# A change to a kernel

A Trainium2 kernel in Tile. Each change is traced through the code before it is run; then its result is given, and at the end why.

## The inputs

From the reference program:

~~~python
D_MODEL = 1024
BATCH = 1
SEQ = 512
DEPTH = 1
NSA_HEADS = 8
NSA_KV_GROUPS = 2
NSA_HEADS_PER_GROUP = NSA_HEADS // NSA_KV_GROUPS
NSA_HEAD_DIM = 64
CMP_BLOCK = 32
CMP_STRIDE = 16
CMP_RATIO = CMP_BLOCK // CMP_STRIDE
CMP_HIDDEN = 256
SLC_BLOCK = 64
SLC_TOPK = 16
WINDOW = 512
Q_BLOCK = 128
GLA_HEADS = 4
GLA_KEY_DIM = 64
GLA_VAL_DIM = 128
GLA_RANK = 16
GLA_TAU = 16.0
GLA_CHUNK = 64
MOE_GROUPS = 4
MOE_EXPERTS_PER_GROUP = 8
MOE_N_EXPERTS = MOE_GROUPS * MOE_EXPERTS_PER_GROUP
MOE_TOPK = 2
MOE_D_FF = 512
ROPE_THETA = 10000.0
EPS = 1e-6
NEG_INF = -1e30
FORCED_SCORE = 1e4
NSA_Q_W = NSA_HEADS * NSA_HEAD_DIM
NSA_KV_W = NSA_KV_GROUPS * NSA_HEAD_DIM
GLA_QK_W = GLA_HEADS * GLA_KEY_DIM
GLA_V_W = GLA_HEADS * GLA_VAL_DIM
IN_SPLITS = (NSA_Q_W,) + (NSA_KV_W,) * 6 + (3 * NSA_HEADS, GLA_QK_W, GLA_QK_W, GLA_V_W, GLA_RANK, GLA_V_W, D_MODEL, D_MODEL)
IN_WIDTH = sum(IN_SPLITS)
kernel_name = "hybrid_nsa_gla_hmoe_block"
~~~

## The kernel

This version passes the check below. Parts that the changes do not touch are left out, as marked.

~~~python
import itertools
import math
from contextlib import ExitStack
import numpy as np
import concourse.bass as bass
import concourse.bacc as bacc
import concourse.tile as tile
from concourse import mybir
from concourse.bass_utils import run_bass_kernel_spmd
F32 = mybir.dt.float32
F32R = mybir.dt.float32r
I32 = mybir.dt.int32
# ... lines 13 to 15 left out
OP = mybir.AluOpType
AX = mybir.AxisListType
PSUM = bass.MemoryType.PSUM
P = 128
T = 512
NT = 4
D = 1024
KD = 8
NE = 32
FF = 512
CAP = 64
EPS = 1e-6
ROOT = D ** -0.5
# ... lines 29 to 39 left out
LEVELS = tuple(range(24, 193, 28))
NSA = (-1, -2, 10, -1, 5, -2, -3, -4, 3, -5, -6, 5, -3, 4, -4, 2, -5, 2, -6, 2, -7, -8, 14, -7, 1, -8, 1,
       -9, -10, 14, -9, 1, -10, 1, -11, -12, 7, -11, 2, -12)
def _w_in_columns():
    r = np.arange
    q = np.concatenate([r(h * 64, h * 64 + 64) for hh in range(4) for h in (hh, hh + 4)])
    chunks = [r(512, 768), r(1304, 1560), r(1560, 1816),
              np.concatenate([r(896, 1024), r(1152, 1280), r(1280, 1304), r(2328, 2344)]),
              r(1816, 2072), r(2072, 2328), r(2344, 2600), r(2600, 2856),
              q[:256], q[256:], np.concatenate([r(768, 896), r(1024, 1152)])]
    chunks += [r(3880 + 256 * i, 4136 + 256 * i) for i in range(4)]
    chunks += [r(2856 + 256 * i, 3112 + 256 * i) for i in range(4)]
# ... lines 52 to 58 stand in the diff
    "M": [("lt", 128), ("wr", 288), ("br", 36), ("i8", 8), ("gffT", 8), ("two", 36)],
}
PK, NPK = {}, {}
for _g, _l in _PACKS.items():
    _o = 0
    for _n, _w in _l:
# ... lines 65 to 67 left out
PK_KEEP = PK["invf"][1]
def _levels():
    return [64, 32, 16, 8, 4, 2, 1]
def build(tc, A, dbg=None):
    nc = tc.nc
    dbg = dbg or {}
    top = ExitStack()
    mm = nc.tensor.matmul
    def pool(name, side, stack=None, **kw):
        return (stack or top).enter_context(tc.tile_pool(name=name, bufs=kw.pop("bufs", 1), side=side,
# ... lines 78 to 83 left out
    nc.sync.dma_start(keep, A["pkE"][:, :PK_KEEP])
    packs = {}
    def cst(n):
        g, o, w = PK[n]
        if g == "E":
            return keep[:, o:o + w] if o < PK_KEEP else packs[g][:, o - PK_KEEP:o - PK_KEEP + w]
        return packs[g][:, o:o + w]
    def load_pack(g, p, tag=None):
        o = PK_KEEP if g == "E" else 0
        packs[g] = p.tile([P, NPK[g] - o], F32, name=tag or "pk" + g)
        nc.sync.dma_start(packs[g], A["pk" + g][:, o:])
# ... lines 95 to 100 left out
    ident = cst("ident")
    E = mybir.EngineType
    Ust = ExitStack()
    upool = pool("upool", "left", Ust)
    Gst = ExitStack()
    gb = pool("decay", "left", Gst)
    r1 = pool("r1", "right")
    wst = pool("wst", "right")
    PSst = ExitStack()
    psz = pool("psz", None, PSst, bufs=2, space=PSUM)
    PS1 = ExitStack()
    psS = pool("psS", None, PS1, bufs=2, space=PSUM)
    psT = pool("psT", None, PS1, bufs=1, space=PSUM)
    psO = pool("psO", None, PS1, bufs=1, space=PSUM)
    uhi = upool.tile([P, KD, T], F32R, name="uhi")
    ulo = upool.tile([P, KD, T], F32R, name="ulo")
    def split(hi, lo, src, lo_engine=nc.vector, gain=None):
        if gain is None:
            nc.scalar.activation(hi, src, AF.Copy)
            lo_engine.tensor_tensor(lo, src, hi.bitcast(F32), op=OP.subtract)
        else:
            nc.scalar.activation(hi, src, AF.Copy, scale=gain)
            nc.vector.scalar_tensor_tensor(lo, src, gain, hi.bitcast(F32), op0=OP.mult, op1=OP.subtract)
    raws = [0]
    def wload(src, K, n, pieces=2, into=None, raws_in=None, gain=None):
        if into:
            hi, lo = (into[0].tile([P, K * n], F32R, name=nm) for nm in into[1:])
        else:
            hi, lo = (wst.tile([P, K * n], F32R, name=nm, bufs=2) for nm in ("whi", "wlo"))
        s = K * n // pieces
        for i in range(pieces):
            c = slice(i * s, (i + 1) * s)
            if raws_in:
                raw = raws_in.tile([P, s], F32, name=f"raw{i}")
            else:
                raw = wst.tile([P, s], F32, name=f"raw{raws[0] % 3}")
# ... lines 137 to 141 left out
    woff = np.cumsum([0] + [1024 * len(c) for c in CHUNKS]).tolist()
    def zload(c, **kw):
        n = len(CHUNKS[c])
        return wload(A["w_in"][woff[c]:woff[c + 1]].rearrange("(p m) -> p m", p=P), KD, n, **kw)
# ... lines 146 to 148 left out
    def z_tok_steps(w, evac, n=256, per=2, into=None):
        hi, lo = w
        for t0 in range(0, NT, per):
            ps = into[t0] if into and t0 in into else psz.tile([P, per, n], F32, name="z")
            for i in range(per):
                ts = slice((t0 + i) * P, (t0 + i + 1) * P)
                for k in range(KD):
                    mm(ps[:, i], uhi[:, k, ts], hi[:, k], start=k == 0, stop=False)
                    mm(ps[:, i], uhi[:, k, ts], lo[:, k], start=False, stop=False)
                    mm(ps[:, i], ulo[:, k, ts], hi[:, k], start=False, stop=k == KD - 1)
                    yield
            evac(t0, ps)
    def z_T_steps(w, half, evac):
        hi, lo = w
        cs = slice(half * P, half * P + P)
        ps = psz.tile([P, T], F32, name="z")
        for k in range(KD):
            mm(ps, hi[:, k, cs], uhi[:, k], start=k == 0, stop=False)
            mm(ps, lo[:, k, cs], uhi[:, k], start=False, stop=False)
            mm(ps, hi[:, k, cs], ulo[:, k], start=False, stop=k == KD - 1)
# ... lines 169 to 173 left out
    R2st = ExitStack()
# ... lines 175 to 196 left out
    for k0, n in FIRST:
        ks = slice(k0, k0 + n)
# ... lines 199 to 219 left out
    for k in range(KD):
        for half in range(2):
            cs = slice(half * P, half * P + P)
# ... lines 223 to 225 left out
    with tc.high_priority(offset=HP):
# ... lines 227 to 246 left out
    tp = psT.tile([P, NT, P], F32, name="T")
    for tt in range(NT):
# ... lines 249 to 277 left out
    cs_ = ep.tile([P, 5, 32], F32, name="cs")
    nc.scalar.activation(sn, ang, AF.Sin)
    nc.scalar.activation(cs_, nn, AF.Sin)
    for tt in range(NT):
# ... lines 282 to 302 left out
    tp = psT.tile([P, NT, P], F32, name="T")
    for tt in range(NT):
# ... lines 305 to 310 left out
        ps = aps[:, hp]
# ... lines 312 to 333 left out
    for half in range(2):
        z_T(w_c1, half, evac_gq)
    X = []
    for kv, half, pe in ((0, 1, "posv"), (1, 0, "posk")):
# ... lines 338 to 352 left out
    with tc.high_priority(offset=HP):
# ... lines 354 to 362 left out
        tp = psT.tile([P, NT, P], F32, name="T")
# ... lines 364 to 371 left out
        vp = psT.tile([P, 64], F32, name="T")
# ... lines 373 to 394 left out
    for half in range(2):
# ... lines 396 to 404 left out
        def f(t0, ps):
            for i in range(2):
                nc.scalar.activation(gvv[:, t0 + i, c0:c0 + 256], ps[:, i], AF.Copy,
                                     scale=rstd[:, t0 + i:t0 + i + 1])
# ... lines 409 to 417 left out
    tp = psT.tile([P, NT, P], F32, name="T")
# ... lines 419 to 456 left out
        ps = psS.tile([P, 8, 2, 64], F32, name="S")
# ... lines 458 to 487 left out
            tp = psT.tile([P, NT, P], F32, name="T")
# ... lines 489 to 494 left out
        def f(t0, ps):
            for i in range(2):
                nc.scalar.activation(Gs[:, t0 + i, c0:c0 + 256], ps[:, i], AF.Copy)
        return f
    def silu_gr(t):
        ts = gp.tile([P, 512], F32, name="tr", bufs=1)
# ... lines 501 to 508 left out
        for half in range(2):
            yield from z_T_steps(w, half, evac)
    def projections():
        todo = [(c, lambda w, e=e: z_tok_steps(w, e)) for c, e in ((4, evac_gv(0)), (5, evac_gv(256)), (6, evac_gr(0)), (7, evac_gr(256)))]
# ... lines 513 to 563 left out
        def f(t, a):
            sp = rp["p"].tile([P, 2, 4, 64], F32R, name="sp", bufs=2)
            a4 = a.rearrange("p (h g) d -> p h g d", g=2)
            nc.scalar.activation(sp[:, :, 0::3], a4, AF.Copy)
            nc.vector.tensor_tensor(sp[:, :, 1:3], a4, sp[:, :, 0::3].bitcast(F32), op=OP.subtract)
            yield
            tp = psT.tile([P, NT, P], F32, name="T")
            s8 = sp.bitcast(F32).rearrange("p h s d -> p (h s d)")
            for j in range(4):
                nc.tensor.transpose(tp[:, j], s8[:, j * P:j * P + P], ident)
            nc.scalar.activation(dst()[:, :, t * P:(t + 1) * P], tp, AF.Copy)
        return f
    def finish_k(t, a):
        ts = slice(t * P, t * P + P)
# ... lines 578 to 582 left out
        tp = psT.tile([P, NT, P], F32, name="T")
# ... lines 584 to 586 left out
        tp = psT.tile([P, NT, P], F32, name="T")
# ... lines 588 to 597 left out
    def ahead_by(n, of=nsa):
# ... lines 599 to 634 left out
    def turned(c):
        tp = psT.tile([P, NT, P], F32, name="T")
        for h in range(4):
            nc.tensor.transpose(tp[:, h], gla[c, "o"][:, h], ident)
        o = oThi[:, :, c * P:c * P + P]
        nc.scalar.activation(o, tp, AF.Copy)
        nc.vector.tensor_tensor(oTlo[:, :, c * P:c * P + P], tp, o.bitcast(F32), op=OP.subtract)
# ... lines 642 to 686 left out
        nc.vector.scalar_tensor_tensor(d, d, 1.0, ps, op0=OP.add, op1=OP.mult)
# ... lines 688 to 694 left out
        nc.vector.scalar_tensor_tensor(d, d, 1.0, ps, op0=OP.add, op1=OP.mult)
# ... lines 696 to 730 left out
        tp = psT.tile([P, NT, P], F32, name="T")
# ... lines 732 to 745 left out
        for tt, br, hp, i, nh, grp in us:
# ... lines 747 to 771 left out
    def transposed(tt, i, nh, pr, grp):
# ... lines 773 to 775 left out
        tp = psT.tile([P, nh * kn, P], F32, name="T")
# ... lines 777 to 780 left out
        if i // nh % 2:
            nc.scalar.activation(dst, tp, AF.Copy)
# ... lines 783 to 791 left out
    def attended(tt):
# ... lines 793 to 796 left out
        nc.scalar.activation(v(oN["hi"]), po_of[tt], AF.Copy)
        nc.vector.tensor_tensor(v(oN["lo"]), po_of[tt], v(oN["hi"]).bitcast(F32), op=OP.subtract)
    ahead_by(16 - FILL0 - (sum(f for f in NSA if f > 0) - 64), gate3)
    fillers = [(lambda i=i: wload(A["w_pg"][i], 4, 512, pieces=4, gain=lambda k: cst("gng")[:, k:k + 1]), lambda w, i=i: proj_steps(w, oThi, oTlo, evac_yb, i))
# ... lines 801 to 803 left out
    def steps():
        yield from gate3
        for i, (_, run) in enumerate(fillers):
            if i + 1 < len(fillers):
                w.append(fillers[i + 1][0]())
            yield from run(w[i])
    todo, done = steps(), [0]
    def fill(upto):
        while done[0] < upto:
            next(todo, None)
            done[0] += 1
    units = []
    for tt in (3, 2, 1, 0):
# ... lines 817 to 821 left out
    first = [n for n, u in enumerate(units) if not n or units[n - 1][0] != u[0]]
# ... lines 823 to 840 left out
    for n, (tt, br, hp, i, nh, grp) in enumerate(units):
        with tc.high_priority(offset=HP):
# ... lines 843 to 845 left out
        with tc.high_priority(offset=HP):
            transposed(tt, i, nh, prs.pop(n), grp)
# ... lines 848 to 854 left out
        if i + nh == 4:
# ... lines 856 to 861 left out
            later.append(fin)
# ... lines 863 to 870 left out
    for i in range(2):
        for _ in proj_steps(wload(A["w_pn"][i], 4, 512), oN["hi"], oN["lo"], evac_ya, i):
# ... lines 873 to 880 left out
    h4 = hpool.tile([P, NT, D], F32, name="h")
    h = [h4[:, t] for t in range(NT)]
    nc.sync.dma_start(h4, A["x"].rearrange("(t p) d -> p t d", p=P))
    W8 = hpool.tile([P, NT, NE // 2, 8], F32R, name="W8")
    val = hpool.tile([P, NT, NE], F32, name="val")
    rstd2 = hpool.tile([P, NT], F32, name="rstd2")
    cint = hpool.tile([P, 1], I32, name="cint")
    wk = pool("work", "right")
    RAst = ExitStack()
    ringA = pool("ring", "right", RAst)
    tiles = [(hpool, f"b{i}", 1, 2) for i in (0, 1)]
    tiles += [(ringA, f"a{i}", 1, 2) for i in (3, 4, 5, 6, 7, 9, 10)] + [(wst, "wlo", 2, 2)] * 2
    EARLY = len(tiles)
    tiles += [(ringA, f"a{i}", 1, 2) for i in range(3)]
# ... lines 895 to 902 stand in the diff
            for k in ks:
                for e in (2 * p, 2 * p + 1):
                    v = A[n][e].rearrange("(p k) f -> p k f", p=P)
                    c = v.shape[1] // 2
                    yield v[:, c * k:c * k + c]
        for p in range(NE // 2):
            yield from rows_of("w_gate", p, range(p > 0, 2))
            yield from rows_of("w_up", p, range(2))
            if p < NE // 2 - 1:
                yield from rows_of("w_gate", p + 1, range(1))
                yield from rows_of("w_down", p, range(2))
        for c0, n in TAIL:
            for e in (NE - 2, NE - 1):
                yield A["w_down"][e].rearrange("(p k) f -> p k f", p=P)[:, :, c0:c0 + n]
    todo = list(pieces())
# ... lines 918 to 923 stand in the diff
        for _ in range(count):
# ... lines 925 to 932 stand in the diff
    def weights():
        taken[0] += 1
        free[0] += 1
        return ready.pop(taken[0] - 1)
    def refill():
        fetch(free[0])
        free[0] = 0
    tokc = wk.tile([P, NT], F32, name="tokc")
    nc.gpsimd.iota(tokc, pattern=[[P, NT]], base=-T, channel_multiplier=1, allow_small_or_imprecise_dtypes=True)
    tokr = wk.tile([P, T], F32, name="tokr")
    nc.gpsimd.iota(tokr, pattern=[[1, T]], base=-T, channel_multiplier=0, allow_small_or_imprecise_dtypes=True)
    for i, f in ((3, 1.0), (7, 0.0)):
        nc.gpsimd.tensor_scalar(W8[:, :, :, i], tokc[:, :, None].to_broadcast([P, NT, NE // 2]), f, 1.0, op0=OP.mult, op1=OP.mult)
    dpool = pool("dram", None, bufs=1, space=bass.MemoryType.DRAM)
    hs = dpool.tile([T, D], F32, name="hs")
    ssq2 = wk.tile([P, NT, 5], F32, name="ssq2")
# ... lines 949 to 953 left out
    vhi = wk.tile([P, 8, P], F32R, name="xb")
    wrs = vhi[:, 4:].rearrange("p a b -> p (a b)")[:, :432].rearrange("p (k n) -> p k n", k=6)
    vhi = vhi[:, :4].rearrange("p (j t) c -> p j t c", j=2)
    vlo = wk.tile([P, 2, 2, P], F32R, name="hdT")
    vT2 = None
    def w_out_done(q, t, ps):
        cq = slice(q * 256, q * 256 + 256)
        d = h[t][:, cq]
        with tc.high_priority(offset=HP):
# ... lines 963 to 966 left out
        with tc.high_priority(offset=HP):
            tp = psT.tile([P, 2, P], F32, name="T")
            for j in range(2):
                nc.tensor.transpose(tp[:, j], d[:, j * P:j * P + P], ident)
            if q < 3:
                hi, lo = (v[:, :, t // 2] for v in (vhi, vlo))
                nc.scalar.activation(hi, tp, AF.Copy)
                nc.vector.tensor_tensor(lo, tp, hi.bitcast(F32), op=OP.subtract)
            else:
                vT = vT2[:, t // 2]
                if t < 2:
                    nc.scalar.activation(vT, tp, AF.Copy)
# ... lines 979 to 987 left out
        for j in range(2):
# ... lines 989 to 994 left out
            else:
                mm(lgs[t], vT[:, j], wr8[:, k], start=False, stop=k == KD - 1, skip_group_check=True)
    loads = ExitStack()
    loads.enter_context(tc.manual_schedule(engines={E.SP}))
    raw_out = []
    for q in range(4):
        w3 = A["w_out"][q].rearrange("p (k n) -> p k n", k=KD)
        if q == 0:
            raw_out.append([wst.tile([P, 4, 256], F32, name=f"raw{i}") for i in (0, 2)])
            for kh in range(2):
                nc.sync.dma_start(raw_out[0][kh], w3[:, 4 * kh:4 * kh + 4])
        else:
            raw = ringA.tile([P, KD, 256], F32, name=f"a{q - 1}")
            nc.sync.dma_start(raw, w3)
            raw_out.append([raw[:, :4], raw[:, 4:]])
    load_pack("M", wst, tag="raw1")
    for i in range(EARLY):
        fetch()
    fetch(2)
    wr8 = cst("wr").rearrange("p (k n) -> p k n", k=KD)
    nc.vector.tensor_tensor(wr8, wr8, cst("gffT")[:, :, None].to_broadcast([P, KD, 36]), op=OP.mult)
    for k, o in enumerate((0, 36)):
        w = wrs[:, :, o:o + 36]
        if k == 0:
# ... lines 1019 to 1029 stand in the diff
    row = lambda i: sm[:, i]
    wide = lambda a, n: a[:, :, None].to_broadcast([P, NT, n])
    tt, red = nc.vector.tensor_tensor, nc.vector.tensor_reduce
    finishing = []
    def advance():
        for g in (finishing[::-1] if q == 3 and kh else list(finishing)):
            if next(g, g) is g:
                finishing.remove(g)
    for q in range(4):
        with tc.manual_schedule(engines={E.PE} if q < 3 else {E.PE, E.Pool}) if True else ExitStack():
            ps2 = [psz.tile([P, 2, 256], F32, name="z") for _ in range(2)]
            for kh in range(2):
                w = wst.tile([P, 2, 4, 256], F32R, name="whi", bufs=2)
# ... lines 1043 to 1045 left out
                for t in (0, 2, 1, 3):
                    ts = slice(t * P, t * P + P)
                    ps = ps2[t // 2][:, t % 2]
                    for k in range(4):
                        mhi, mlo = (m[:, k, ts] for m in Mt[kh])
                        mm(ps, mhi, w[:, 0, k], start=t % 2 == 0 and kh == 0 and k == 0, stop=False, skip_group_check=True)
                        mm(ps, mhi, w[:, 1, k], start=False, stop=False, skip_group_check=True)
# ... lines 1053 to 1059 stand in the diff
                        for tt_ in range(NT):
                            c = tt_ % 2 * 256 + tt_ // 2 * P
                            mm(lgs[tt_], lgTs[:, c:c + P], cst("two")[:72], start=tt_ in (0, 3), stop=False, skip_group_check=True)
                    if kh:
                        finishing.append(w_out_done(q, t, ps))
                        next(finishing[-1])
            while finishing and q == 3:
                advance()
            if q == 3:
                with tc.high_priority(offset=HP):
                    for c in (slice(0, 3), slice(3, 4)):
                        red(row(0)[:, c], ssq2[:, c], axis=AX.X, op=OP.add)
                        nc.gpsimd.tensor_tensor(rstd2[:, c], row(0)[:, c], nhalf[:, c], op=OP.pow)
    ps = psS.tile([P, T], F32, name="S")
# ... lines 1074 to 1077 left out
    tmpr = wk.tile([P, 8, P], F32R, name="xb")
    ltr, onr = tmpr[:, 0], tmpr[:, 1]
    nc.gpsimd.tensor_copy(ltr, cst("lt"))
    nc.gpsimd.tensor_copy(onr, one.to_broadcast([P, P]))
    L = temp(NT, 36)
    for t in range(NT):
        nc.vector.scalar_tensor_tensor(L[:, t], lgs[t], rstd2[:, t:t + 1], cst("br"), op0=OP.mult, op1=OP.add)
    Lg = L[:, :, :4]
    iota = cst("i8")
    def first_max(x, n, m, s1, s2):
        red(m, x, axis=AX.X, op=OP.max)
        tt(s1, x, wide(m, n), op=OP.is_equal)
        nc.vector.scalar_tensor_tensor(s1, s1, -100.0, iota[:, None, :n].to_broadcast([P, NT, n]),
                                       op0=OP.mult, op1=OP.add)
        red(row(1), s1, axis=AX.X, op=OP.min)
        tt(s2, s1, wide(row(1), n), op=OP.is_equal)
# ... lines 1094 to 1098 left out
    gsel = g4[:, 1][:, :, :, None].to_broadcast([P, NT, 4, 8])
# ... lines 1100 to 1108 left out
    tt(e8[:, 2:4], iota[:, None, None].to_broadcast([P, 2, NT, 8]),
       at8[:, :, :2].rearrange("p t c -> p c t")[:, :, :, None].to_broadcast([P, 2, NT, 8]), op=OP.is_equal)
    tt(e8[:, 4], e8[:, 2], e8[:, 3], op=OP.add)
    Sel = tmpr[:, 2].rearrange("p (t g e) -> p t g e", t=NT, g=4)
    over = lambda a: a[:, :, None, :].to_broadcast([P, NT, 4, 8])
# ... lines 1114 to 1116 left out
    rk = psz.tile([P, NT + 1, NE], F32, name="z")
    rkf = rk.rearrange("p t e -> p (t e)")
    mm(rkf[:, :NT * NE], ltr, Sf, start=True, stop=False, skip_group_check=True)
    for t in range(1, NT + 1):
        mm(rkf[:, t * NE:], onr, Sf[:, :(NT + 1 - t) * NE], start=False, stop=t == NT, skip_group_check=True)
# ... lines 1122 to 1125 left out
    tt(row(8), row(7), row(6), op=OP.mult)
# ... lines 1127 to 1134 left out
    for i in range(2):
        for c in range(2):
            nc.gpsimd.tensor_tensor(W8[:, :, :, 4 * i + c].rearrange("p t (g e) -> p t g e", g=4),
                                    parts8[:, i, :, c::2].bitcast(F32)[:, :, None, :].to_broadcast([P, NT, 4, 4]),
                                    g4[:, 1][:, :, :, None].to_broadcast([P, NT, 4, 4]), op=OP.mult)
        nc.gpsimd.tensor_copy(W8[:, :, :, 4 * i + 2], wide(r2[:, i].bitcast(F32), NE // 2))
    slot = cst("slot")
    rows = (slice(0, 64), slice(64, 128))
# ... lines 1143 to 1157 stand in the diff
    nc.vector.tensor_copy(cint, cmax)
    dump("val", val)
    PSst.close()
    PMst = ExitStack()
    pp = pool("psM", None, PMst, space=PSUM)
    while used[0] < SLOTS:
        fetch(1)
# ... lines 1165 to 1197 stand in the diff
        red(s4, tp.rearrange("p i c -> p c i"), axis=AX.X, op=OP.add)
        nc.vector.tensor_copy(cw[:, 1:2], s4[:, 2:3])
        for i in range(2):
            nc.vector.tensor_tensor(cw[rows[i], 0:1], s4[rows[i], i:i + 1], s4[rows[i], 2:3], op=OP.mult)
        idx = None
        if pair > 0:
            idx = wk.tile([P, 1], I32, name="idx", bufs=2)
            nc.vector.tensor_scalar(idx, s4[:, 3:4], float(T), None, op0=OP.add)
        slots[pair] = cw, idx
    def spread(pair):
        nc.vector.tensor_scalar(ohs.rearrange("p t s -> p (t s)"), tokr, slots[pair][0][:, 5:6], None, op0=OP.is_equal)
    def combine(yh, c0):
        cs = slice(c0, c0 + 512)
        for t in range(NT):
            ps = pp.tile([P, 512], F32, name="ccTT"[t], bufs=2)
            for i, y in enumerate(yh):
                mm(ps, ohs[:, t].bitcast(y.dtype), y, start=i == 0, stop=i == len(yh) - 1)
            tt(acc[t][:, cs], acc[t][:, cs], ps, op=OP.add)
    def scaled(y, cw, c0=0):
        hi, lo = (t[:, c0:c0 + y.shape[1]] for t in (yhi, ylo))
        nc.scalar.activation(hi, y, AF.Copy, scale=cw[:, 0:1])
        nc.vector.scalar_tensor_tensor(lo, y, cw[:, 0:1], hi.bitcast(F32), op0=OP.mult, op1=OP.subtract)
        return hi, lo
    oy = wst.tile([P, 2, 512], F32R, name="raw1")
# ... lines 1222 to 1228 stand in the diff
    loads.enter_context(tc.manual_schedule(engines={E.PE}))
    for pair in range(NE // 2):
        last = pair == NE // 2 - 1
        def rest_of(pcw, py, pyh, pair=pair, last=last):
            combine(pyh, 0)
            pyh = scaled(py[:, 512:], pcw)
            yield
            yield
            yield
            combine(pyh, 512)
# ... lines 1239 to 1245 stand in the diff
            if 0 in ks:
                ab[pair, tag] = pp.tile([P, FF], F32, name=tag)
            ps = ab[pair, tag]
            for k in ks:
                if k % 4 == 0:
# ... lines 1251 to 1275 stand in the diff
            cw = slots[pair][0]
            between = rest_of(*before)
            for tag, k in [("g", k) for k in range(4, KD, 2)] + [("u", k) for k in range(0, KD, 2)]:
                up_proj(tag, (k, k + 1))
                next(between, None)
        sl = wk.tile([P, FF], F32, name="pkM")
# ... lines 1282 to 1287 stand in the diff
                pass
            order.close()
        if not last:
            tp = pp.tile([P, 4, P], F32, name="T", bufs=2)
            for j in range(4):
                nc.tensor.transpose(tp[:, j], sl[:, j::4], ident)
            hdT = sl.rearrange("p (j s) -> p j s", j=4)
            nc.vector.tensor_copy(hdT[:, :2], tp[:, :2])
# ... lines 1296 to 1303 stand in the diff
                    w = [weights() for _ in range(2)]
                for half in range(2):
                    hs_ = slice(half * 512, half * 512 + 512)
                    for i in range(2):
                        mm(y[rows[i], hs_], hdT[:, j, rows[i]], w[i][:, j % 2, hs_], start=j == 0, stop=j == 3)
                if j % 2:
                    refill()
                if j == 1 and pair + 2 < NE // 2:
# ... lines 1312 to 1325 stand in the diff
                nc.tensor.transpose(tp, sl[:, j::4], ident)
                if j % 2:
                    nc.scalar.activation(hdT[:, j], tp, AF.Copy)
                else:
                    nc.vector.tensor_copy(hdT[:, j], tp)
            ss3 = wk.tile([P, NT, 3], F32, name="ss3")
            nc.vector.memset(ss3[:, :, 1:2], EPS)
            rs3 = wk.tile([P, 2, NT], F32, name="rs3")
            gh2 = [ringA.tile([P, 2, D], F32, name=n) for n in ("a3", "a4")]
            gh = [gh2[t // 2][:, t % 2] for t in range(NT)]
            def scale_of(t):
                ts = slice(t, t + 1)
                nc.gpsimd.tensor_tensor(rs3[:, 0, ts], rs3[:, 0, ts], ss3[:, t, 2:], op=OP.add)
                nc.gpsimd.tensor_tensor(rs3[:, 1, ts], rs3[:, 0, ts], nhalf[:, ts], op=OP.pow)
                return rs3[:, 1, ts]
            def down(i):
                c0, n = TAIL[i]
                yt = pp.tile([P, n], F32, name="guy"[i])
                w = [weights() for _ in range(2)]
                for j in range(4):
                    for r in range(2):
                        mm(yt[rows[r]], hdT[:, j, rows[r]], w[r][:, j], start=j == 0, stop=j == 3)
                o = slice(c0 % 512, c0 % 512 + n)
                def high():
                    nc.scalar.activation(yhi[:, o], yt, AF.Copy, scale=cw[:, 0:1])
                def low():
                    nc.vector.scalar_tensor_tensor(ylo[:, o], yt, cw[:, 0:1], yhi[:, o].bitcast(F32), op0=OP.mult, op1=OP.subtract)
                return high, low
            def spread_out(i, tags, per):
                c0, n = TAIL[i]
                o = slice(c0 % 512, c0 % 512 + n)
                out = []
                for t in range(NT):
                    if t % per == 0:
                        ps = pp.tile([P, per, n], F32, name=tags[t], **({} if tags[t] in "guy" else dict(bufs=2)))
                    for v, y in enumerate((yhi, ylo)):
                        mm(ps[:, t % per], ohs[:, t].bitcast(y.dtype), y[:, o], start=v == t % per == 0,
                           stop=v == 1 and t % per == per - 1, skip_group_check=True)
                    out.append(ps[:, t % per])
                return out
            def add_of(i, t, ps):
                cs = slice(TAIL[i][0], sum(TAIL[i]))
                tt(acc[t][:, cs], acc[t][:, cs], ps, op=OP.add)
            def square(t, half):
                jk = wk.tile([P, 512], F32, name="pkM")
                nc.scalar.activation(jk, acc[t][:, 512 * half:512 * half + 512], AF.Square, scale=ROOT,
                                     accum_out=ss3[:, t, 2 * half:2 * half + 1])
            def scaled_out(t, r):
                nc.scalar.activation(gh[t][:, :512], gh[t][:, :512], AF.Copy, scale=r)
                nc.vector.scalar_tensor_tensor(gh[t][:, 512:], acc[t][:, 512:], r, gfin[:, 512:], op0=OP.mult, op1=OP.mult)
                nc.sync.dma_start(A["out"][t * P:(t + 1) * P, :], gh[t])
            loads.enter_context(tc.manual_schedule(engines={E.Activation, E.DVE}))
            high, low = down(0)
            high(), low()
            high, low = down(1)
            p0 = spread_out(0, "ccTT", 1)
            high1, low1 = down(2)
            high()
            for t in range(NT):
                add_of(0, t, p0[t])
                nc.gpsimd.tensor_tensor(gh[t][:, :512], acc[t][:, :512], gfin[:, :512], op=OP.mult)
# ... lines 1387 to 1411 left out
    Ost = ExitStack()
    op_ = pool("over", "left", Ost)
    oq = pool("psV", None, Ost, bufs=2, space=PSUM)
    nmax = nc.values_load(cint[0:1, 0:1], min_val=0, max_val=T)
    with tc.If(nmax > CAP):
        wov = op_.tile([P, NT, NE], F32, name="wov")
        w16 = lambda t: t.rearrange("p t (c i) -> p t c i", i=2)
        wf = W8.bitcast(F32)
        wsum = op_.tile([P, NT, NE], F32, name="wsum")
        nc.vector.tensor_tensor(w16(wsum), wf[:, :, :, :2], wf[:, :, :, 4:6], op=OP.add)
        nc.vector.scalar_tensor_tensor(wov, val, CAP - 1000.0, wsum, op0=OP.is_ge, op1=OP.mult)
# ... lines 1423 to 1429 stand in the diff
                tp = oq.tile([P, NT, P], F32, name="a")
                for k in range(4):
                    nc.tensor.transpose(tp[:, k], vf[:, k0 + k], ident)
                nc.vector.tensor_tensor(vT4[k0 // 4][:, :, t * P:t * P + P], tp,
                                        cst("gff8")[:, k0:k0 + 4, None].to_broadcast([P, 4, P]), op=OP.mult)
        with tc.For_i(0, NE) as e:
            W = {}
            for n, k in (("w_gate", KD), ("w_up", KD), ("w_down", 4)):
                W[n] = op_.tile([P, k, 4096 // k], F32, name=n)
                nc.sync.dma_start(W[n], A[n][bass.ds(e, 1)].rearrange("o (p k) f -> p (o k) f", p=P))
# ... lines 1440 to 1442 left out
            for j in range(4):
                a = oq.tile([P, T], F32, name="a")
                b = oq.tile([P, T], F32, name="b")
                for k in range(KD):
                    mm(a, W["w_gate"][:, k, j::4], vT4[k // 4][:, k % 4], start=k == 0, stop=k == KD - 1)
                for k in range(KD):
                    mm(b, W["w_up"][:, k, j::4], vT4[k // 4][:, k % 4], start=k == 0, stop=k == KD - 1)
                nc.scalar.activation(hd4[:, j], a, AF.Silu)
                nc.vector.tensor_tensor(hd4[:, j], hd4[:, j], b, op=OP.mult)
            for t in range(NT):
                for half in range(2):
                    hs = slice(half * 512, half * 512 + 512)
                    a = oq.tile([P, T], F32, name="a")
                    for j in range(4):
                        mm(a, hd4[:, j, t * P:t * P + P], W["w_down"][:, j, hs], start=j == 0, stop=j == 3)
                    nc.vector.scalar_tensor_tensor(acc[t][:, hs], a, wc[:, t:t + 1], acc[t][:, hs], op0=OP.mult, op1=OP.add)
        gh2 = [r1.tile([P, 2, D], F32, name=n) for n in ("s3", "s4")]
        gh = [gh2[t // 2][:, t % 2] for t in range(NT)]
        for t in range(NT):
            nc.vector.tensor_tensor(gh[t], acc[t], gfin, op=OP.mult)
# ... lines 1463 to 1465 left out
            nc.sync.dma_start(A["out"][t * P:(t + 1) * P, :], gh[t])
    Ost.close()
    top.close()
def pack(inputs):
    f = lambda n: np.ascontiguousarray(np.asarray(inputs[n]))
    x = f("x")[0]
    d = {"x": x, "xT": np.ascontiguousarray(x.T.reshape(KD, P, T).transpose(1, 0, 2))}
    w_in = f("w_in")[0]
    d["w_in"] = np.concatenate([np.ascontiguousarray(
        w_in[:, c].reshape(KD, P, len(c)).transpose(1, 0, 2)).reshape(-1) for c in CHUNKS])
    pos = f("positions")[0]
    pi = np.zeros((P, 5), pos.dtype)
    pi[:, :4] = pos.reshape(NT, P).T
    for g in range(2):
        pi[64 + g * 31:64 + g * 31 + 31, 4] = pos[16 * np.arange(31) + 31]
    d["pos"] = pi
    wpn = f("w_proj_nsa")[0].reshape(2, 4, 64, D).transpose(0, 2, 1, 3).reshape(P, 4, D)
    halves = lambda w: np.ascontiguousarray(np.stack([w[:, :, :512], w[:, :, 512:]])).reshape(2, P, -1)
    d["w_pn"] = halves(wpn)
    d["w_pg"] = halves(f("w_proj_gla")[0].reshape(4, P, D).transpose(1, 0, 2))
    wo = f("w_out")[0].reshape(KD, P, 4, 256).transpose(2, 1, 0, 3)
    d["w_out"] = np.ascontiguousarray(wo).reshape(4, P, -1)
    for n in "kv":
        d["w1" + n] = np.ascontiguousarray(f("cmp_w1_" + n)[0].reshape(16, P, 256).transpose(1, 0, 2))
    pk = {g: np.zeros((P, n), np.float32) for g, n in NPK.items()}
    def put(n, a):
        g, o, w = PK[n]
        a = np.asarray(a)
        pk[g][:a.shape[0], o:o + w] = a.reshape(a.shape[0], w)
    put("gmix", f("g_mix")[0].reshape(KD, P).T)
    put("ba", f("gla_b_a")[0].reshape(2, P).T)
    for n in "kv":
        put("pos" + n, f("cmp_pos_" + n)[0].reshape(16, 2, 64).transpose(1, 2, 0).reshape(P, 16))
        put("b2" + n, np.repeat(f("cmp_b2_" + n), P, 0))
        put("w2" + n, f("cmp_w2_" + n)[0].reshape(2, P, 64).transpose(1, 0, 2))
    put("b1", np.repeat(np.stack([f("cmp_b1_v")[0], f("cmp_b1_k")[0]]), 64, 0))
    put("wa2", np.concatenate([f("gla_w_a2")[0]] * 3))
# ... lines 1503 to 1508 stand in the diff
    put("hmask", np.stack([i < 64, i >= 64], 1))
    half = np.arange(32, dtype=np.float32) / np.float32(32)
    inv = (np.float32(1) / np.float32(10000.0) ** half).astype(np.float32)
    put("invf", np.repeat(inv[None], P, 0))
    row = i % 62
    put("rowmask", np.stack([row < 31, row >= 31], 1))
    put("scan", np.repeat((np.arange(T) % P != 0)[None], P, 0))
    n62 = np.arange(62) % 31
    ok = (16 * n62[None, None] + 31) <= (np.arange(NT)[None, :, None] * P + i[:, None, None])
    put("cmpm", np.where(ok, 0.0, BIG).astype(np.float32))
    put("ok0", ok[:, 0])
    cm = np.zeros((P, T), np.float32)
    cm[:, 384:] = np.where(i[None] <= i[:, None], 0.0, BIG)
    put("cm", cm)
    put("gng", f("gla_norm_g")[0].reshape(4, P).T)
    put("lt", i[:, None] < i[None])
    put("slot", np.repeat(np.arange(64)[None] - 1000.0, P, 0))
    put("i8", np.repeat(np.arange(8)[None] * 1.0, P, 0))
    put("two", np.concatenate([np.eye(36)] * 2))
    for g, a in pk.items():
# ... lines 1529 to 1535 stand in the diff
    nc = bacc.Bacc("TRN2", target_bir_lowering=False, num_devices=1,
                   dynamic_dma_scratch_size=1024)
    A = {n[3:]: nc.dram_tensor(n, a.shape, mybir.dt.from_np(a.dtype), kind="ExternalInput").ap()
         for n, a in arrays.items()}
    A["out"] = nc.dram_tensor("out", (T, D), F32, kind="ExternalOutput").ap()
    with tile.TileContext(nc, schedule_with_timeline_sim=True) as tc:
        build(tc, A)
    r = run_bass_kernel_spmd(nc, [arrays], core_ids=[0])
    return r.results[0]["out"].reshape(1, T, D)
~~~

## The check

Each version is built for the chip and then run in the instruction-level simulator with its race detector on. The run must end, and the outputs must be finite and agree with the reference within bounds. A version can fail by a data race, a semaphore race, a deadlock, NaN or inf, wrong values, a read of memory that it has not written, or a refusal by the build. The simulator fills memory that was never written with NaN and refuses most reads of bytes that still belong to an earlier tile. Tile gives a tile its slot at its first write; tiles of one tag take their slots in the order in which the code first writes them, while other ready work may be reordered; a deadlock over slots is found when the kernel is built. The race detector takes semaphore waits and drains, with what follows from them, as order. Queue order serves between TensorE's matmuls and transposes, except in the row-tile case below; on another engine it does not order a compute instruction's write after an earlier compute instruction's read, whatever the distance. It also counts as data races, when nothing orders them, two engines on one PSUM bank and 32-partition quadrant, reads included; two matmuls from different row tiles of one tiling mode into one bank and quadrant; and two Pool instructions in which different Q7 cores both read or both write the same 16 partitions, the cores being counted from each operand's start partition. A wait on an engine's compute instruction covers its earlier compute instructions. Most reads of SBUF or PSUM bytes last written under another tensor's name are refused, padding included.

## Change 1, to the kernel above

~~~diff
--- before.py
+++ after.py
@@ -52,7 +52,7 @@
     return chunks
 CHUNKS = _w_in_columns()
 _PACKS = {
-    "E": [("gmix", 8), ("ident", 128), ("slot", 64), ("gff8", 8), ("none", 8), ("invf", 32), ("rowmask", 2), ("posv", 16), ("posk", 16),
+    "E": [("gmix", 8), ("ident", 128), ("slot", 64), ("gff8", 8), ("gfT", 8), ("invf", 32), ("rowmask", 2), ("posv", 16), ("posk", 16),
           ("b1", 256), ("b2v", 64), ("b2k", 64), ("w2v", 128), ("w2k", 128)],
     "G": [("ba", 2), ("hmask", 2), ("wa2", 256), ("scan", 512)],
     "A": [("cmpm", 248), ("ok0", 62), ("cm", 512), ("gng", 4)],
@@ -895,8 +895,14 @@
     for i in (2, 4):
         tiles += [(wst, "whi", 2, 2)] + [(r1, f"s{j}", 1, 2) for j in (i, (i + 1) % 5)]
     tiles[EARLY:EARLY] = [(r1, "s5", 1, 2), (r1, "s1", 1, 2)]
+    tiles += [((wk, "xb"), (wst, "raw2"))]
     SLOTS = len(tiles)
     ring = []
+    class Parts:
+        def __init__(self, tiles, n):
+            self.tiles, self.n = tiles, n
+        def __getitem__(self, at):
+            return self.tiles[at[1] // self.n][(at[0], at[1] % self.n) + at[2:]]
     TAIL = ((0, 512), (512, 256), (768, 256))
     def pieces():
         def rows_of(n, p, ks):
@@ -918,6 +924,12 @@
     ready, at, used, taken, free = {}, [0], [0], [0], [0]
     def load(i, t):
         k, n = todo[i].shape[1:]
+        if isinstance(t, tuple):
+            both = [x[:, :k // 2 * n].rearrange("p (k f) -> p k f", k=k // 2) for x in t]
+            for j, x in enumerate(both):
+                nc.sync.dma_start(x, todo[i][:, k // 2 * j:k // 2 * (j + 1)])
+            ready[i] = Parts(both, k // 2)
+            return
         ready[i] = t[:, :k * n].rearrange("p (k f) -> p k f", k=k)
         nc.sync.dma_start(ready[i], todo[i])
     def fetch(count=1):
@@ -925,8 +937,12 @@
             if at[0] == len(todo):
                 return
             if used[0] == len(ring) and tiles:
-                p_, tag, b, n = tiles.pop(0)
-                ring.append(p_.tile([P, n * 1024], F32, name=tag, bufs=b))
+                place = tiles.pop(0)
+                if len(place) == 2:
+                    ring.append(tuple(p_.tile([P, 1024], F32, name=tag) for p_, tag in place))
+                else:
+                    p_, tag, b, n = place
+                    ring.append(p_.tile([P, n * 1024], F32, name=tag, bufs=b))
             load(at[0], ring[used[0] % SLOTS])
             at[0] += 1
             used[0] += 1
@@ -1019,11 +1035,12 @@
             nc.scalar.activation(w, wr8[:, :6], AF.Copy)
         else:
             nc.vector.tensor_tensor(w, wr8[:, :6], wrs[:, :, :36].bitcast(F32), op=OP.subtract)
-    tmp, used_ = wk.tile([P, D], F32, name="xa"), [0]
+    tmp, used_ = [wk.tile([P, 512], F32, name=n) for n in ("xl", "xh")], [0, 0]
     def temp(*shape):
         n = math.prod(shape)
-        t = tmp[:, used_[0]:used_[0] + n]
-        used_[0] += n
+        i = int(used_[0] + n > 512)
+        t = tmp[i][:, used_[i]:used_[i] + n]
+        used_[i] += n
         names = " ".join("abc"[:len(shape)])
         return t.rearrange(f"p ({names}) -> p {names}", **dict(zip("abc", shape)))
     sm = temp(9, NT)
@@ -1053,7 +1070,7 @@
                         mm(ps, mlo, w[:, 0, k], start=False, stop=kh == 1 and k == 3, skip_group_check=True)
                     advance()
                     if q == 3 and kh and t == 0:
-                        lgTs = tmp[:72, 512:]
+                        lgTs = tmp[1][:72]
                         nc.vector.tensor_copy(lgTs, lgT)
                         vT2 = wk.tile([P, 2, 2, P], F32, name="hdT")
                     if q == 3 and kh and t == 2:
@@ -1143,15 +1160,16 @@
     fl2 = lambda t: t.rearrange("p a b -> p (a b)")
     def ranks(c):
         nc.vector.scalar_tensor_tensor(val[:, :, c], S4[:, :, c], -1000.0, rk[:, :NT, c], op0=OP.mult, op1=OP.add)
-    def one_hot(quad):
-        oh = wst.tile([P, NT, 4, CAP], F32R, name="raw2")
-        for t in range(NT):
-            tt(oh[:, t], slot[:, None, :].to_broadcast([P, 4, CAP]),
-               val[:, t, 4 * quad:4 * quad + 4][:, :, None].to_broadcast([P, 4, CAP]), op=OP.is_equal)
-        return oh
+    def one_hot(oh, pair, ts=slice(0, NT)):
+        n = ts.stop - ts.start
+        tt(oh[:, ts], slot[:, None, None, :].to_broadcast([P, n, 2, CAP]),
+           val[:, ts, 2 * pair:2 * pair + 2][:, :, :, None].to_broadcast([P, n, 2, CAP]), op=OP.is_equal)
     with tc.high_priority(offset=HP), tc.manual_schedule(engines={E.DVE}):
         ranks(slice(0, 4))
-        oh = one_hot(0)
+        ohp = [wk.tile([P, NT, 2, CAP], F32R, name=n) for n in ("pkM", "hdT")]
+        one_hot(ohp[0], 0, slice(0, 2))
+        one_hot(ohp[0], 0, slice(2, NT))
+        one_hot(ohp[1], 1)
         ranks(slice(4, NE))
     cmax = wk.tile([P, 1], F32, name="cmax")
     red(cmax, rk[:, NT], axis=AX.X, op=OP.max)
@@ -1165,33 +1183,34 @@
     for t in range(NT):
         nc.sync.dma_start(hs[t * P:(t + 1) * P, :], h[t])
     def gather_rows(pair):
-        nc.gpsimd.indirect_dma_start(out=rows_in, out_offset=None, in_=hs[:, :],
+        nc.gpsimd.indirect_dma_start(out=rows_f, out_offset=None, in_=hs[:, :],
                                      in_offset=bass.IndirectOffsetOnAxis(ap=slots[pair][1][:, :1], axis=0),
                                      bounds_check=T - 1, oob_is_err=False)
     def turn_rows(pair):
-        xs[pair] = wk.tile([P, KD, P], F32, name="x" + "ab"[pair % 2])
         tp = pp.tile([P, KD, P], F32, name="y")
         for k in range(KD):
-            nc.tensor.transpose(tp[:, k], rows_in[:, k::KD], ident)
+            nc.tensor.transpose(tp[:, k], rows_f[:, k::KD], ident)
         return tp
-    def turned(pair, tp):
-        for ks in ((slice(0, 4), slice(4, 8)) if pair == 0 else (slice(0, 8),)):
-            nc.vector.tensor_tensor(xs[pair][:, ks], tp[:, ks], cst("gff8")[:, ks, None].to_broadcast([P, ks.stop - ks.start, P]), op=OP.mult)
+    def turned(pair, tp, half):
+        x = wk.tile([P, 4, P], F32, name="x" + "lh"[half])
+        xs.setdefault(pair, []).append(x)
+        ks = slice(4 * half, 4 * half + 4)
+        nc.vector.tensor_tensor(x, tp[:, ks], cst("gff8")[:, ks, None].to_broadcast([P, 4, P]), op=OP.mult)
     def first_rows():
         for half in range(2):
             cs = slice(half * 512, half * 512 + 512)
             ps = pp.tile([P, 512], F32, name="cT"[half], bufs=2)
             for t in range(NT):
-                mm(ps, fl2(oh[:, t, :2]).bitcast(F32), h[t][:, cs], start=t == 0, stop=t == NT - 1)
+                mm(ps, fl2(ohp[0][:, t]).bitcast(F32), h[t][:, cs], start=t == 0, stop=t == NT - 1)
             if half == 0:
-                nc.scalar.activation(rows_in[:, cs], ps, AF.Copy)
+                nc.scalar.activation(rows_f[:, cs], ps, AF.Copy)
             else:
-                nc.vector.tensor_copy(rows_in[:, 512:768], ps[:, :256])
-                nc.scalar.activation(rows_in[:, 768:], ps[:, 256:], AF.Copy)
+                nc.vector.tensor_copy(rows_f[:, 512:768], ps[:, :256])
+                nc.scalar.activation(rows_f[:, 768:], ps[:, 256:], AF.Copy)
     def slots_of(pair):
         tp = pp.tile([P, 2, 4], F32, name="c", bufs=2)
         for t in range(NT):
-            mm(tp.rearrange("p i c -> p (i c)"), fl2(oh[:, t, pair % 2 * 2:pair % 2 * 2 + 2]), W8[:, t, pair],
+            mm(tp.rearrange("p i c -> p (i c)"), fl2((ohp[pair] if pair < 2 else ohr)[:, t]), W8[:, t, pair] if pair < 2 else W8[:, t, pair].bitcast(F32),
                start=t == 0, stop=t == NT - 1)
         cw = wk.tile([P, 6], F32, name="cw", bufs=4)
         s4 = cw[:, 2:]
@@ -1222,7 +1241,8 @@
     ohs, yhi = oy[:, 0].rearrange("p (t s) -> p t s", t=NT), oy[:, 1]
     ylo = None
     acc = h
-    rows_in = wst.tile([P, D], F32, name="raw0")
+    rows_f = rows_in = wst.tile([P, D], F32, name="raw0")
+    ohr = rows_in[:, :512].rearrange("p (t e c) -> p t e c", t=NT, e=2)
     before = None
     slots, xs = {}, {}
     ab, halves = {}, {}
@@ -1239,7 +1259,8 @@
             if not last:
                 tp = turn_rows(pair + 1)
                 spread(pair)
-                turned(pair + 1, tp)
+                turned(pair + 1, tp, 0)
+                high.append(tp)
                 return
             spread(pair)
         def up_proj(tag, ks, pair=pair):
@@ -1251,25 +1272,32 @@
                     halves[tag] = [weights() for _ in range(2)]
                 w = halves[tag]
                 for i in range(2):
-                    mm(ps[rows[i]], xs[pair][:, k, i * CAP:i * CAP + CAP], w[i][:, k % 4], start=k == 0, stop=k == KD - 1)
+                    mm(ps[rows[i]], xs[pair][k // 4][:, k % 4, i * CAP:i * CAP + CAP], w[i][:, k % 4], start=k == 0, stop=k == KD - 1)
                 if k % 4 == 3:
                     refill()
-        order = ExitStack()
-        if pair == NE // 2 - 2:
-            gfin = wst.tile([P, D], F32, name="raw2")
-            nc.sync.dma_start(gfin, A["gfin"])
+        order, high = ExitStack(), []
+        if last:
+            gfin = wst.tile([P, D], F32, name="raw0")
+            for half in range(2):
+                ps = pp.tile([P, 4, P], F32, name="c", bufs=2)
+                for j in range(4):
+                    mm(ps[:, j], cst("gfT")[:, 4 * half + j:4 * half + j + 1].to_broadcast([P, P]), ident, start=True, stop=True)
+                nc.scalar.activation(gfin[:, half * 512:half * 512 + 512], ps.rearrange("p j c -> p (j c)"), AF.Copy)
         if pair == 0:
             order.enter_context(tc.manual_schedule(engines={E.Activation, E.DVE}))
         if pair == 0:
             first_rows()
-            turned(0, turn_rows(0))
+            tp = turn_rows(0)
+            turned(0, tp, 0)
+            turned(0, tp, 1)
             slots_of(0)
             slots_of(1)
             gather_rows(1)
             for tag, k in [("g", k) for k in range(0, KD, 2)] + [("u", k) for k in range(0, KD, 2)]:
                 up_proj(tag, (k, k + 1))
                 if (tag, k) == ("u", 4):
-                    turned(1, turn_rows(1))
+                    high.append(turn_rows(1))
+                    turned(1, high[0], 0)
             cw = slots[0][0]
             ylo = wk.tile([P, 512], F32R, name="hdT")
         else:
@@ -1282,6 +1310,9 @@
         nc.scalar.activation(sl, ab[pair, "g"], AF.Silu, scale=cw[:, 1:2])
         if not last:
             tt(sl, sl, ab[pair, "u"], op=OP.mult)
+            turned(pair + 1, high[0], 1)
+            if pair + 2 < NE // 2:
+                one_hot(ohr, pair + 2)
             up_proj("g", range(4), pair + 1)
         else:
             for _ in between:
@@ -1296,8 +1327,6 @@
             nc.scalar.activation(hdT[:, 2:], tp[:, 2:], AF.Copy)
             if 0 < pair < NE // 2 - 2:
                 slots_of(pair + 2)
-            if pair == 0:
-                oh = one_hot(1)
             y = pp.tile([P, D], F32, name="y")
             for j in range(4):
                 if j % 2 == 0:
@@ -1312,14 +1341,12 @@
                     if pair == 0:
                         slots_of(2)
                     gather_rows(pair + 2)
-                    if pair % 2 and pair + 3 < NE // 2:
-                        oh = one_hot((pair + 3) // 2)
             if pair == 0:
                 spread(0)
             order.close()
             before = (cw, y, scaled(y[:, :512], cw))
         else:
-            hdT = wk.tile([P, 4, P], F32, name="xb")
+            hdT = wk.tile([P, 4, P], F32, name="xl")
             for j in range(4):
                 tt(sl[:, j::4], sl[:, j::4], ab[pair, "u"][:, j::4], op=OP.mult)
                 tp = pp.tile([P, P], F32, name="Tc"[j % 2], bufs=2)
@@ -1423,7 +1450,7 @@
         vT4 = [wst.tile([P, 4, T], F32, name=n, bufs=2) for n in ("whi", "wlo")]
         vf = r1.tile([P, KD, P], F32, name="s2")
         for t in range(NT):
-            hx = wst.tile([P, D], F32, name="raw0")
+            hx = wst.tile([P, D], F32, name="raw2")
             nc.sync.dma_start(hx, hs[t * P:(t + 1) * P, :])
             nc.vector.tensor_scalar(vf, hx.rearrange("p (a k) -> p k a", k=KD), rstd2[:, t:t + 1], None, op0=OP.mult)
             for k0 in (0, 4):
@@ -1503,6 +1530,7 @@
     put("wr", np.concatenate([f("w_grp")[0], f("w_exp")[0]], 1).reshape(KD, P, 36).transpose(1, 0, 2))
     put("gff8", f("g_ffn")[0].reshape(P, KD))
     put("gffT", f("g_ffn")[0].reshape(KD, P).T)
+    put("gfT", f("g_final").reshape(KD, P).T)
     put("br", np.repeat(np.concatenate([f("b_grp")[0], f("b_exp")[0]])[None], P, 0))
     i = np.arange(P)
     put("ident", np.eye(P))
@@ -1529,7 +1557,6 @@
         d["pk" + g] = a
     for n in ("w_gate", "w_up", "w_down"):
         d[n] = f(n)[0]
-    d["gfin"] = np.repeat(f("g_final")[None], P, 0)
     return d
 def kernel(**inputs):
     arrays = {"in_" + n: a for n, a in pack(inputs).items()}
~~~

### Trace

1. The hunks, in the diff's order:
   - Pack E: `("none", 8)` becomes `("gfT", 8)`, same width and offset.
   - Ring: one more place, `((wk, "xb"), (wst, "raw2"))`, so SLOTS grows by one. Class `Parts`, a tuple branch in `load` and another in `fetch`.
   - Scratch: `tmp` "xa" [P,1024] becomes "xl" and "xh", [P,512] each. `lgTs` moves to `tmp[1][:72]`.
   - `one_hot` works per pair. `ohp` takes wk tags "pkM" and "hdT"; later pairs write `ohr`, the first 512 columns of `rows_in` (raw0).
   - `turned` works per half into "xl"/"xh".
   - `gfin` is built by matmul into raw0 in the last pair, with input `gfin` removed.
   - Last `hdT` moves to "xl", and `hx` moves to raw2.

2. Ring geometry. The tile list holds 2+7+2=11 places (EARLY), then s5 and s1, then a0 to a2, then two groups of three: 22, now 23. The calls before the w_out loops fetch 11 and 2, so place 23 is reached only in `while used[0] < SLOTS`, after all routing code. A gate piece is [P,4,512]: k=4, n=512, each half takes 2*512=1024 columns, `Parts` n=2. Reading `w[i][:, k % 4]` with 3 gives tile 1, row 1. A down piece is [P,2,1024]: halves of 1024, n=1; `[:, j % 2, hs_]` with 1 gives tile 1, row 0, and the trailing slice is kept. Tail pieces are [P,4,512] or [P,4,256]: n=2, and `w[r][:, j]` is the same form. Indices agree.

3. Can the new load block SP? SP is in manual order and the `hs` stores come after it. The load waits for `tmpr` ("xb") and `raw_out[0]` (raw2). The printed readers of `tmpr` are the `rk` matmuls and routing work, none needing `hs` or a later SP load. Raw2 is no longer taken by `oh` or the old `gfin`. No cycle is visible, only possible delay.

4. Does the shifted slot map upset the tail? `gh2` retakes a3 and a4. It is first written by gpsimd after `high1, low1 = down(2)`, so every tail weight matmul already stands earlier on the manually ordered PE. No fetch follows, since `at[0] == len(todo)`. That ordering closes it.

5. Scratch split. `sm` takes 36, `L` 144, the rest are partly left out. `i = int(used_[0] + n > 512)` sends a non-fitting one to the second tile. Whether the second stays within 512 depends on unprinted shapes; those lines are left out. `lgTs` covers all columns of tmp[1] and is read by PE before the routing temps overwrite it, a tracked dependency. The space is 2+2 KiB in place of 4, and pkM and hdT keep 2 KiB.

6. First one-hots. `ohp[0]` is [P,4,2,64], 512 words. In `one_hot`, val's operand has steps 32, 1, 0: three free dims. Already present is `at8[...]` broadcast to [P,2,NT,8] through `tt`, equally three unmergeable free dims, so the form is legal. Pair 0 reads val 0:2 and pair 1 reads 2:4, both written by `ranks(slice(0, 4))`. `ohp[0]` is last read by `slots_of(0)`, before `sl` takes pkM; `ohp[1]` by `slots_of(1)`, before `ylo` is first written by `scaled`. Before it, hdT held `vT2`, whose readers are earlier matmuls.

7. Is xl overwritten while pair p still needs it? For p>0 the chunks are g4, g6, u0, u2, u4, u6, with one `next` after each. Segment one ends at the first yield after g4; the next two are empty; the fourth, after u2, runs `combine`, `turn_rows`, `spread`, `turned(..., 0)`. The u0 and u2 chunks cover k=0..3, the last reads of xs[p][0]. Then u4 and u6 read only xs[p][1]. `turned(pair + 1, high[0], 1)` follows the Silu and product, after u6. Pair 0 writes the low half after u4, equally safe. Then `up_proj("g", range(4), pair + 1)` reads only half 0. Middle pair 7 is identical, and pair 14 makes xs[15].

8. Is `high[0]` always filled? Four nexts exhaust `rest_of`, whose `high.append(tp)` resolves to the list renewed by `order, high = ExitStack(), []`. Pair 15 returns without append and takes the else branch. The later `high, low = down(0)` comes when no generator remains.

9. PSUM "y": `turn_rows` takes its single two-bank slot after `scaled(py[:, 512:])`. Now `tp` lives until the second `turned`, which is traced before `y = pp.tile([P, D]...)`. PE writes `y` only after that DVE read, and DVE's read waits on nothing behind `y`. In pair 0, with ACT and DVE manual, the order product, turned half 1, one_hot, then transposes' copies also has no back edge.

10. `ohr` aliases rows. In pair 0, `turn_rows(1)` has read all columns when `one_hot(ohr, 2)` writes 0:512; `slots_of(2)` reads; `gather_rows(2)` overwrites. For pairs 1 to 13, `slots_of(pair + 2)` precedes the gather at j==1. Pair 14 makes none. All go through one tile, so the name is one and the order is tracked. Operand dtypes: `ohr` is F32 and W8 is bitcast to F32 there.

11. Empty slots: idx becomes 0+512, above `T - 1`, so the gather skips the row. Could the stale row spoil a value? Columns 0:512 then hold 0 or 1 (for pair 1, older rows), the rest older rows: finite and written. cw is 0, so Silu gets 0 and the product is 0; `spread` compares 0 with tokr in [-512,-1] and matches none.

12. `gfin`: gfT[p,k]=g[128k+p]. Each matmul gives out[m,n]=gfT[n,4half+j], so column 128(4half+j)+n is g of that index, which is right. Output is 512 words, one bank; four `start=True` groups at disjoint columns do not accumulate, and the Trainium skill's PSUM page says the flag clears bits, not data. The stationary operand is a step-0 SBUF F32 view of [P,1]; that page names no bar. ACT then writes raw0, whose last reader is `turn_rows(15)` in pair 14. gfT lies before "invf", so it is in `keep`, filled by `put("gfT")`.

13. Overflow: `gfin` stays live in raw0, so `hx` uses raw2, whose ring pieces are consumed. Does any unseen line use "none" or `A["gfin"]`? Unprinted; the printed uses are gone.

14. Weighing: no fault followed. The riskiest new access is `ohr` over the gathered rows, closed by `turn_rows(pair + 1)` before `one_hot(ohr, pair + 2)` and by `slots_of` before `gather_rows`. Remaining doubt is the unseen temp sizes and the broadcast stationary operand. The forecast is a pass.

Verdict before the run: it passes the check (chance of passing: 77 in 100).

### Result

The version passed the check. It also gave the right result on a Trainium2 chip.

## Why change 1 passed

A near version deadlocked:

~~~text
DeadlockException: Deadlock detected!
Tile raw0_6987 (needed by I-6988, InstDMACopy from kernel.py::1455) is waiting for a slot of tag 'raw0' (without tag= or offset=, a tile's tag is its name) of pool 'wst' (bufs=1); all of that tag's slots are held by raw0_6737.
If the tiles on a line above must be live at the same time, raise bufs= for their tag or give some of them another tag.
  line 1569, in kernel: with tile.TileContext(nc, schedule_with_timeline_sim=True) as tc:
~~~

From that version to this one:

~~~diff
--- before.py
+++ after.py
@@ -1211,5 +1211,5 @@
         tp = pp.tile([P, 2, 4], F32, name="c", bufs=2)
         for t in range(NT):
-            mm(tp.rearrange("p i c -> p (i c)"), fl2((ohp[pair] if pair < 2 else ohr)[:, t]), W8[:, t, pair],
+            mm(tp.rearrange("p i c -> p (i c)"), fl2((ohp[pair] if pair < 2 else ohr)[:, t]), W8[:, t, pair] if pair < 2 else W8[:, t, pair].bitcast(F32),
                start=t == 0, stop=t == NT - 1)
         cw = wk.tile([P, 6], F32, name="cw", bufs=4)
@@ -1242,6 +1242,5 @@
     ylo = None
     acc = h
-    rows_in = wst.tile([P, D], F32R, name="raw0")
-    rows_f = rows_in.bitcast(F32)
+    rows_f = rows_in = wst.tile([P, D], F32, name="raw0")
     ohr = rows_in[:, :512].rearrange("p (t e c) -> p t e c", t=NT, e=2)
     before = None
@@ -1452,5 +1451,5 @@
         vf = r1.tile([P, KD, P], F32, name="s2")
         for t in range(NT):
-            hx = wst.tile([P, D], F32, name="raw0")
+            hx = wst.tile([P, D], F32, name="raw2")
             nc.sync.dma_start(hx, hs[t * P:(t + 1) * P, :])
             nc.vector.tensor_scalar(vf, hx.rearrange("p (a k) -> p k a", k=KD), rstd2[:, t:t + 1], None, op0=OP.mult)
~~~

Change 1 puts `gfin` in wst tag `raw0`, written in the last pair. Its last reader, `nc.vector.tensor_tensor(gh[t], acc[t], gfin, op=OP.mult)`, stands at the end of the overflow block, after the loop that fills `hx`. The tag has one slot (`bufs=1` in the message), so no tile that is first written between those two and on which that read depends, as it does on `hx` through `acc`, may share it. The line that keeps this right is `hx = wst.tile([P, D], F32, name="raw2")`.

The near version kept `hx` in `raw0`. Its message stops I-6988, an `InstDMACopy` at `kernel.py::1455`; counted from the printed hunk, that is `nc.sync.dma_start(hx, ...)`. The holder raw0_6737 is likely `gfin`, the last `raw0` tile written before `hx`; the message does not name the variable. `gfin` is freed only after its overflow read, and that read follows `hx`. The rule comes from the message. The two F32R and bitcast hunks have no part in it.

In `raw2`, the earlier holder is half of the added ring place. Its pieces are consumed by matmuls before the block, and no later tile takes the tag. The kernel before the change had the mirror arrangement: `gfin` in `raw2`, `hx` in `raw0`.

The build finds this deadlock, so the near version has no program for a chip. The passing version also gave the right result on one.

The trace in hindsight. Step 13 decided it: "`gfin` stays live in raw0, so `hx` uses raw2". It quotes neither the late read of `gfin` nor the last reads of the ring's `raw2` half, so the slot is closed only briefly; step 14 ranks `ohr` as the riskiest access instead. Recounted: 22 places become 23, six up-projection chunks with the fourth `next` exhausting `rest_of`, and `slots_of(pair + 2)` for pairs 1 to 13. Step 5 rested on left-out temp shapes and step 13 on unprinted uses of "none" and `A["gfin"]`. The result settles these and the broadcast stationary operand of step 12, for the simulator and for the chip run.

To carry over. When a change moves a long-lived tile to another single-slot tag, list every later tile of that tag, conditional blocks included, and check that none on which the moved tile's last read depends is first written before that read.
